# Two modulated attention-convolution layers, with dense then routed-expert feed-forward

A Trainium2 kernel in Tile, and a series of changes to it. Each change is traced through the code, then its result is given.

The kernel carries 256 tokens, held in `x_sb` as two tiles of 128 rows, through two layers of modulation, normalisation, attention with a convolution branch, and a feed-forward, which in the second layer is a routed mixture of eight experts. The SP queue loads the weights listed in `plan` in its order: entries with a count are split into `hi` and `lo` halves by ScalarE and VectorE and used by `mm3`, while entries with count 0 are read raw through `whole`. In `moe` two lanes of experts are interleaved in `units`, and each pass of the loop does the gate and up products of one unit and then the down product of the unit before it. A wide expert uses the whole output height, and a narrow one runs groups of 32 tokens in four 32-partition strips in `streams`. Tile inserts the semaphores and hands out the slots, and the expert loop sits under `tc.manual_schedule()`.

## The inputs

The reference program's inputs, by name, type and shape:

~~~text
x: float32 [1, 256, 1024]
c: float32 [1, 1024]
w_ada: float32 [2, 1024, 6144]
b_ada: float32 [2, 6144]
norm_mix_g: float32 [2, 1024]
norm_ffn_g: float32 [2, 1024]
w_in: float32 [2, 1024, 2560]
w_out: float32 [2, 1024, 1024]
conv_w: float32 [2, 31, 1, 512]
conv_b: float32 [2, 512]
conv_ln_g: float32 [2, 512]
conv_ln_b: float32 [2, 512]
q_norm_g: float32 [2, 64]
k_norm_g: float32 [2, 64]
rel_bias: float32 [2, 8, 257]
ffn_w_gate: float32 [1, 1024, 2816]
ffn_w_up: float32 [1, 1024, 2816]
ffn_w_down: float32 [1, 2816, 1024]
moe_w_router: float32 [1, 1024, 8]
moe_b_router: float32 [1, 8]
moe_w_gate: float32 [1, 8, 1024, 3584]
moe_w_up: float32 [1, 8, 1024, 3584]
moe_w_down: float32 [1, 8, 3584, 1024]
~~~

## The kernel

This version passes the check below. Parts that the changes do not touch are left out, as marked.

~~~python
import math
from contextlib import ExitStack
import concourse.bass as bass
import concourse.tile as tile
from concourse import mybir
from concourse.masks import make_identity
from concourse._compat import with_exitstack
F32 = mybir.dt.float32
F32R = mybir.dt.float32r
I32 = mybir.dt.int32
U32 = mybir.dt.uint32
AF = mybir.ActivationFunctionType
ALU = mybir.AluOpType
AX = mybir.AxisListType
P = 128
D = 1024
S = 256
NT = 2
KT = 8
H = 8
HD = 64
CW = 31
NE = 8
NPE = (15, 19)
FILL = (1, 1, 1, 0, 1, 10)
NDVE = 9
PT0 = (52, 13, 23, 22)
PT1 = (29, 49, 15, 36)
RAW = 9
AUX = 29
SPARE8 = (0, 10, 11)
SPARE4 = (1, 6, 8)
EARLY = 7
CAPS = (3, 4, 3, 3, 3, 2, 2, 2)
LANES = (0, 2, 1, 3), (5, 4, 6, 7)
STAGGER = 3
NR = NE - 1
EPS = 1e-6
NORM = D ** 0.5 / -8192.0
NEG = -1e30
G = 2048
N_FFC = 11
N_FFD = 5
N_GU = 14
N_DN = 7
PUMP0 = (4, 8, 2, 6, 5, 10, 1, 32, 5, 6, 9, 60, 23)
PUMP1 = (0, 10, 5, 7, 2, 0, 11, 24, 13, 7, 13, 30, 34)
@with_exitstack
def kernel_body(ctx, tc, x, cvec, wada, bada, wga, wqkv, wout, wfgu, wfd, wfd2,
                      wmgu, wmd, cols, bias, wrt, brt, out):
    nc = tc.nc
    PSUM = bass.MemoryType.PSUM
    const = ctx.enter_context(tc.tile_pool(name="const", bufs=1))
    rawp = ctx.enter_context(tc.tile_pool(name="raw", bufs=RAW))
    hip = ctx.enter_context(tc.tile_pool(name="hip", bufs=3))
    lop = ctx.enter_context(tc.tile_pool(name="lop", bufs=3))
    sm = ctx.enter_context(tc.tile_pool(name="sm", bufs=4))
    pacc = ctx.enter_context(tc.tile_pool(name="pacc", bufs=4, space=PSUM))
    pb = ctx.enter_context(tc.tile_pool(name="pb", bufs=4, space=PSUM))
    def bank(name):
        return pb.tile([P, 512], F32, tag="b", name=name)
    def accbank(name):
        return pacc.tile([P, 512], F32, tag="acc", name=name)
    pools, bufs = {}, {}
    def sized(tag):
        def f(name, shape, dt=F32):
            return pools["wk"].tile(shape, dt, tag=tag, name=name, bufs=bufs[tag])
        return f
    a8, a4, a2 = sized("a8"), sized("a4"), sized("a2")
    x_sb = const.tile([P, NT, D], F32, name="x_sb")
    c_sb = const.tile([P, KT], F32, name="c_sb")
    nc.sync.dma_start(c_sb, cvec)
    bada_sb = const.tile([P, 96], F32, name="bada_sb")
    cols_sb = const.tile([P, cols.shape[1]], F32, name="cols_sb")
    wrt_sb = const.tile([P, KT, NE], F32, name="wrt_sb")
    brt_sb = const.tile([P, NE], F32, name="brt_sb")
    def small_loads():
        nc.sync.dma_start(bada_sb, bada)
        nc.sync.dma_start(x_sb, x)
        nc.sync.dma_start(cols_sb, cols)
    COL = {}
# ... lines 82 to 87 left out
    ident = const.tile([P, P], F32, name="ident")
    make_identity(nc, ident)
    ones_m = const.tile([P, P], F32, tag="ones_m", name="ones_m")
    nc.gpsimd.memset(ones_m, 1.0 / 512.0)
    ones_1 = const.tile([P, P], F32, name="ones_1")
    nc.gpsimd.memset(ones_1, 1.0)
    tri = const.tile([P, P], F32, name="tri")
    nc.gpsimd.affine_select(tri, ones_1, pattern=[[1, P]], compare_op=ALU.is_gt, fill=0.0,
                            base=0, channel_multiplier=-1)
    iota_f = const.tile([P, P], F32, name="iota_f")
    nc.gpsimd.iota(iota_f, pattern=[[1, P]], base=1, channel_multiplier=0,
                   allow_small_or_imprecise_dtypes=True)
    cs = const.tile([P, KT], F32, name="cs")
    nc.scalar.activation(cs, c_sb, AF.Silu)
    crep = const.tile([P, KT, 32], F32, tag="crep", name="crep")
    nc.vector.tensor_copy(crep, cs[:, :, None].to_broadcast([P, KT, 32]))
    def load(ap, n=4096, mk=lambda s: (rawp, "raw", G)):
        raw = []
        for h in range(n // G):
            src = ap[h] if isinstance(ap, list) else ap[:, h * G:h * G + G]
            pool, tag, w = mk(h)
            raw.append([])
            for o_ in range(0, G, w):
                r = pool.tile([P, w], F32, tag=tag, name="raw", bufs=bufs.get(tag))
                nc.sync.dma_start(r, src[:, o_:o_ + w])
                raw[-1].append(r)
        return raw
    def half_hi(raw, s):
        hi = hip.tile([P, G], F32R, tag="hi", name="hi")
        ps = raw[s // G]
        for i, r in enumerate(ps):
            w = G // len(ps)
            nc.scalar.activation(hi[:, i * w:(i + 1) * w], r, AF.Copy)
        return hi
    def half_lo(raw, s, hi):
        lo = lop.tile([P, G], F32R, tag="lo", name="lo")
        ps = raw[s // G]
        for i, r in enumerate(ps):
            w = slice(i * G // len(ps), (i + 1) * G // len(ps))
            nc.vector.tensor_tensor(lo[:, w], r, hi[:, w].bitcast(F32), op=ALU.subtract)
        return lo
    plan = []
    for l in range(2):
        first = (wqkv[l, 0], wga[l, 0]) if l else (wga[l, 0], wqkv[l, 0])
        plan += [(w, 4096) for w in (*first, wqkv[l, 1], wga[l, 1], wqkv[l, 2])]
        plan += [(wout[l, 1], 0), (wout[l, 0], 4096)]
        if l == 0:
            gu = [(wfgu[c], 4096) for c in range(N_FFC)]
            dn = [(wfd[c], 4096) for c in range(N_FFD)]
            plan.append(gu[0])
            for i in range(N_FFD):
                plan += gu[2 * i + 1:2 * i + 3] + [dn[i]]
            plan.append((wfd2, 2048))
    first_gu = len(plan)
    runs = [[(e, c) for e in lane for c in range(N_DN)] for lane in LANES]
    units = runs[0][:STAGGER]
    for u in zip(runs[0][STAGGER:], runs[1]):
        units += u
    units += runs[1][-STAGGER:]
    after = {e: n for lane in LANES for e, n in zip(lane, lane[1:])}
    order = {0: 0}
    def of_slot(w, e, *parts):
        def f(c, h):
            v = w[0, c] if e == 0 else w[bass.ds(order[e], 1), c].rearrange("o p n -> (o p) n")
            return v[:, h * G:h * G + G]
        return lambda: [f(*p) for p in parts]
    def wide(e):
        return CAPS[e] == 4
    def down_chunk(e, c):
        return of_slot(wmd, e, (c, 0), (c, 1)), 4096 if wide(e) else 0
    for i, (e, c) in enumerate(units):
        parts = [[(2 * c + a, h) for h in range(2)] for a in range(2)]
        plan += [(of_slot(wmgu, e, *p), 4096 if wide(e) else 0) for p in (parts if wide(e) else zip(*parts))]
        if i:
            plan.append(down_chunk(*units[i - 1]))
    plan.append(down_chunk(*units[-1]))
    halves = [(k, s) for k, (_, n) in enumerate(plan) for s in range(0, n, G)]
    limit = [sum(k < first_gu for k, _ in halves)]
    raws, his, los, used = [], [], [], [0]
    def need(k):
        while len(raws) <= min(k, len(plan) - 1):
            i = len(raws)
            ap, n = plan[i]
            def mk(h):
                m = 2 * (i - first_gu) + h
                if m in SPARE8:
                    return pools["wk"], "a8", G
                if m in SPARE4:
                    return pools["wk"], "a4", G // 2
                if i >= first_gu and not any(n_ for _, n_ in plan[i - 6:i + 3]):
                    at = m % 15
                    return ((rawp, "raw", G), (hip, "hi", G), (lop, "lo", G))[(at >= 9) + (at >= 12)]
                return rawp, "raw", G
            raws.append(load(ap() if callable(ap) else ap, n or 4096, mk))
    def ahead(nhi, nlo=None, pre=True):
        for _ in range(nhi):
            if len(his) < limit[0]:
                k, s = halves[len(his)]
                need(k + pre)
                his.append(half_hi(raws[k], s))
            else:
                need(len(raws) + pre)
        for _ in range(nhi if nlo is None else nlo):
            if len(los) < limit[0]:
                k, s = halves[len(los)]
                los.append(half_lo(raws[k], s, his[len(los)]))
    def blk(la=2, pre=True):
        i = used[0]
        used[0] += 1
        ahead(max(0, i + 1 + la - len(his)), max(0, i + 1 + la - len(los)), pre)
        return his[i], los[i]
    def whole(lead=1):
        k = [i for i, (_, n) in enumerate(plan) if n == 0][wholes[0]]
        wholes[0] += 1
        need(k + lead)
        def rows(h, i):
            r = raws[k][h]
            n = 4 // len(r)
            return r[i // n][:, i % n * 512:i % n * 512 + 512]
        return rows
    wholes = [0]
    def split_act(f, hi, lo):
        nc.scalar.activation(hi, f, AF.Copy)
        nc.vector.tensor_tensor(lo, f, hi.bitcast(F32), op=ALU.subtract)
    def mm3(o_, a, b, first, last):
        nc.tensor.matmul(o_, a[1], b[0], start=first, stop=False)
        nc.tensor.matmul(o_, a[0], b[0], start=False, stop=False)
        nc.tensor.matmul(o_, a[0], b[1], start=False, stop=last)
    def rsqrt(v, shape, tag, between=lambda: None):
        y = sm.tile(shape, F32, tag=tag + "y", name="rs_y", bufs=2)
        t = sm.tile(shape, F32, tag=tag + "t", name="rs_t", bufs=2)
# ... lines 219 to 229 left out
    vcol = const.tile([P, 2, 12, 4], F32, name="vcol")
# ... lines 231 to 233 left out
    def ada_view(raw):
        w = [r.rearrange("p (j c) -> p j c", j=KT // 2) for r, in raw]
        return lambda j: w[j // 4][:, j % 4]
    def ada_load():
        i = len(ada_raw)
        if i < len(ada_order):
            ada_raw.append(load(wada[ada_order[i]]))
    def ada_rows(l, ch, ps):
        rows = const.tile([P, P], F32, tag="rows", name="rows", bufs=2)
        nc.scalar.activation(rows, ps[:, 0:P], AF.Copy)
        ada_flush()
        ada_pend.append((l, ch, rows))
    def ada(pre=True, after=None):
        i = ada_done[0]
        ada_done[0] += 1
# ... lines 249 to 262 left out
    def ada_next(n):
        for _ in range(min(n, len(ada_order) - ada_done[0])):
            ada()
    def ada_through(n):
        ada_next(n - ada_done[0])
        ada_flush()
    def ada_flush():
        while ada_pend:
            l, ch, rows = ada_pend.pop()
            ps = bank("ps_adat")
            nc.tensor.transpose(ps[:, 0:P], rows, ident)
            r = (l * 12 + ch) * 4
            nc.vector.tensor_tensor(vcol[:, l, ch, :], ps[:, 0:P:32], bada_sb[:, r:r + 4], op=ALU.add)
    def ada_steps(l, chs):
        steps, ws, accs = [], {}, {}
        def fetch(ch):
            if ch in chs:
                ws[ch] = ada_view(load(wada[l, ch]))
# ... lines 281 to 291 left out
        def total(ch):
            ps = bank("ps_adas")
            for g in range(4):
                nc.tensor.matmul(ps[32 * g:32 * g + 32, 0:P], ones_1[:, 0:32], accs[ch][:, g * P:(g + 1) * P],
                                 start=True, stop=True)
            ada_rows(l, ch, ps)
# ... lines 298 to 302 left out
        return steps, lambda: total(chs[-1])
    def bcast(col, name, between=lambda: None):
        dst = a4(name, [P, D])
        dgs = [a2("dg", [P, 4, P]) for i in range(2)]
        for i, dg in enumerate(dgs):
            nc.vector.tensor_tensor(dg, ident[:, None, :].to_broadcast([P, 4, P]),
                                    col[:, 4 * i:4 * i + 4, None].to_broadcast([P, 4, P]), op=ALU.mult)
        between()
        for i, dg in enumerate(dgs):
            ps = bank("ps_bc")
            nc.tensor.matmul(ps, ones_1, dg.rearrange("p a s -> p (a s)"), start=True, stop=True)
            nc.scalar.activation(dst[:, i * 512:(i + 1) * 512], ps, AF.Copy)
        return dst
    def vec(l, v):
        return vcol[:, l, 2 * v:2 * v + 2, :].rearrange("p a b -> p (a b)")
    def scale_col(l, v, ng, name):
        a = const.tile([P, KT], F32, name=name)
        for q in range(2):
            s = slice(4 * q, 4 * q + 4)
            nc.vector.scalar_tensor_tensor(a[:, s], vec(l, v)[:, s], 1.0, ng[:, s], op0=ALU.add, op1=ALU.mult)
        return a
    def norm_sq(t, st=None, hfs=(0, 1)):
        xn, ss = st or (a4("xn", [P, D]), sm.tile([P, 2], F32, tag="ss", name="ss"))
        for hf in hfs:
            sl = slice(hf * 512, hf * 512 + 512)
            nc.scalar.activation(xn[:, sl], x_sb[:, t, sl], AF.Square, accum_out=ss[:, hf:hf + 1])
        return xn, ss
    def norm_rs(*ss):
        v, y, w = [[sm.tile([P, 1], F32, tag=tag, name=tag, bufs=3) for _ in ss] for tag in ("ssv", "ny", "nt")]
# ... lines 332 to 344 left out
        return y
    def norm_scale(t, xn, y, act=False):
        if act:
            nc.vector.tensor_scalar(y, y, NORM, None, op0=ALU.mult)
            nc.scalar.activation(xn, x_sb[:, t, :], AF.Identity, scale=y)
        else:
            nc.vector.tensor_scalar(xn, x_sb[:, t, :], y, NORM, op0=ALU.mult, op1=ALU.mult)
    def norm_trans(xn, mk):
        pss = []
        for q in range(2):
            ps = mk("ps_t").rearrange("p (j s) -> p j s", j=4)
            for j in range(4):
                nc.tensor.transpose(ps[:, j, :], xn[:, (4 * q + j) * P:(4 * q + j + 1) * P], ident)
            pss.append(ps)
        return pss
# ... lines 360 to 371 left out
    def norm_hi(fj, t, q, dst):
        ts, js = slice(t * P, (t + 1) * P), slice(4 * q, 4 * q + 4)
        if len(dst) == 2:
            nc.scalar.activation(dst[0][:, js, ts], fj, AF.Copy)
    def norm_lo(fj, t, q, dst):
        ts, js = slice(t * P, (t + 1) * P), slice(4 * q, 4 * q + 4)
        if len(dst) == 2:
            nc.vector.tensor_tensor(dst[1][:, js, ts], fj, dst[0][:, js, ts].bitcast(F32), op=ALU.subtract)
    def norm_dst():
        return a8("hThi", [P, KT, S], F32R), a8("hTlo", [P, KT, S], F32R)
    def residual(ps, g_bc, t, hf):
        tmp = a2("res", [P, 512])
        nc.vector.tensor_tensor(tmp, ps, g_bc[:, hf * 512:hf * 512 + 512], op=ALU.mult)
        xs = x_sb[:, t, hf * 512:hf * 512 + 512]
        nc.vector.tensor_tensor(xs, xs, tmp, op=ALU.add)
    def close_block(acc, g_bc, mm, A, B, dst, fill):
        st = {}
        def res(t):
            for hf in range(2):
                residual(acc[t][hf], g_bc, t, hf)
                st[t] = norm_sq(t, st.get(t), (hf,))
        def mod(t, q, dve):
            f[t, q] = norm_mod(p[t][q], t, q, A, B, dst, dve)
        def his(t):
            for q in range(2):
                norm_hi(f[t, q], t, q, dst)
        def los(t):
            for q in range(2):
                norm_lo(f[t, q], t, q, dst)
# ... lines 401 to 422 left out
    def proj(w, hhi, hlo, bk, h, js=range(4), tiles=range(NT)):
        for j in js:
            for t in tiles:
                ts, k = slice(t * P, (t + 1) * P), 4 * h + j
                mm3(bk[t], (hhi[:, k, ts], hlo[:, k, ts]), [v[:, j * 512:j * 512 + 512] for v in w],
                    k == 0, k == KT - 1)
    def ga(w, hhi, hlo, ps=None, parts=((0, range(KT)), (1, range(KT)))):
        if ps is None:
            ps = bank("ps_ga").rearrange("p (a s) -> p a s", a=2)
        whi, wlo = (v.rearrange("p (a j c) -> p a j c", a=2, j=KT) for v in w)
        for a, js in parts:
            for j in js:
                mm3(ps[:, a, :], (whi[:, a, j, :], wlo[:, a, j, :]), (hhi[:, j, :], hlo[:, j, :]),
                    j == 0, j == KT - 1)
        return ps
    def mix(l, late, close, hhi, hlo, head=None):
# ... lines 439 to 456 left out
        def tap():
            pump(1)
        diags, cvp = [], []
        ptaps = list(range(CW - NPE[l], CW))
        def diag():
            if ptaps:
                dg = a4("dgc", [P, 8, P])
                for k in range(min(8, len(ptaps))):
                    i = ptaps.pop(0)
                    nc.scalar.activation(dg[:, k, :], ident, AF.Copy, scale=cw[:, 3, i:i + 1])
                    diags.append((dg[:, k, :], i))
        def pe_taps(n):
            for dg, i in diags[:n]:
                nc.tensor.matmul(cvp[0][:, 0:S], dg, zp[:, 3, i:i + S], start=i == CW - NPE[l], stop=i == CW - 1)
            del diags[:n]
        def pe_done():
            if NPE[l] == CW:
                nc.scalar.activation(cv[:, 3, :], cvp[0][:, 0:S], AF.Identity, bias=COL["cb", l][:, 3:4])
            elif NPE[l]:
                nc.vector.tensor_tensor(cv[:, 3, :], cv[:, 3, :], cvp[0][:, 0:S], op=ALU.add)
        def pt(i):
            pump((PUMP0, PUMP1)[l][i])
        def glu(a, ps):
            sg = a2("sg", [P, S])
            nc.scalar.activation(sg, ps[:, 0], AF.Sigmoid)
            nc.vector.tensor_tensor(zp[:, a, CW - 1:], ps[:, 1], sg, op=ALU.mult)
            taps[a] = list(range(CW - NPE[l] if a == 3 else CW))
        def qk_norm(bk):
            ss = sm.tile([P, NT, H], F32, tag="qss", name="qss")
# ... lines 486 to 489 left out
            v = sm.tile([P, NT, H], F32, tag="qssv", name="qssv")
# ... lines 491 to 497 left out
        def qk_trans(qh, g, name):
            xT = a4(name, [P, 4, S])
            for t in range(NT):
                ps = bank("ps_qt").rearrange("p (a s) -> p a s", a=4)
                for a in range(4):
                    nc.tensor.transpose(ps[:, a, :], qh[t][:, 2 * a:2 * a + 2, :].rearrange("p h d -> p (h d)"), ident)
                nc.scalar.activation(xT[:, :, t * P:(t + 1) * P], ps, AF.Copy, scale=g)
            return xT
        rden = [sm.tile([P, H], F32, tag="rden", name="rden") for _ in range(NT)]
# ... lines 507 to 517 left out
        def soft_max(qt, h0, hg, bk):
            nk = (qt + 1) * P
            s_sb = a4("s_sb", [P, hg, nk])
            nm = sm.tile([P, hg], F32, tag="nm", name="nm")
# ... lines 522 to 525 left out
            den = sm.tile([P, hg], F32, tag="den", name="den")
# ... lines 527 to 552 left out
        def att_out(qt):
            o_sb = a2("o_sb", [P, H, HD])
            nc.vector.tensor_tensor(o_sb, po[qt], rden[qt][:, :, None].to_broadcast([P, H, HD]), op=ALU.mult)
            ps = bank("ps_ot").rearrange("p (a s) -> p a s", a=4)
            for a in range(4):
                nc.tensor.transpose(ps[:, a, :], o_sb[:, 2 * a:2 * a + 2, :].rearrange("p h d -> p (h d)"), ident)
            return ps
        def att_evac(qt, ps):
            nc.scalar.activation(yf[:, :, qt * P:(qt + 1) * P], ps, AF.Copy)
# ... lines 562 to 569 left out
        def ln_var(sq):
# ... lines 571 to 575 left out
            v = sm.tile([P, NT], F32, tag="lnv", name="lnv")
# ... lines 577 to 581 left out
            return dg
        def ln_apply(dg):
            ps = bank("ps_r")
            nc.tensor.matmul(ps[:, 0:S], ones_1, dg.rearrange("p t s -> p (t s)"), start=True, stop=True)
# ... lines 586 to 593 left out
        def out_att(w, ks):
            for k in ks:
                for t in range(NT):
                    for hf in range(2):
                        nc.tensor.matmul(acc[t][hf], yf[:, k, t * P:(t + 1) * P],
                                         w(k // 2, 2 * (k % 2) + hf),
                                         start=k == 0, stop=False)
        def out_conv(w, t, ks):
            for k in ks:
                for hf in range(2):
                    o_ = (k % 2) * D + hf * 512
                    mm3(acc[t][hf], (yhi[:, k, t * P:(t + 1) * P], ylo[:, k, t * P:(t + 1) * P]),
                        [v[:, o_:o_ + 512] for v in w[k // 2]], False, k == 3)
# ... lines 607 to 637 left out
        T = a8("T", [P, H, S])
# ... lines 639 to 666 left out
        warm = sm.tile([P, 1], F32, tag="warm", name="warm")
# ... lines 668 to 724 left out
        def down(w, h, i, t, hf, first, last):
            for k in range(2):
                o_ = k * D + hf * 512
                mm3(acc[t][hf], [v[:, 2 * i + k, t * P:(t + 1) * P] for v in h],
                    [v[:, o_:o_ + 512] for v in w], first and k == 0, last and k == 1)
# ... lines 730 to 740 left out
        def aux():
            done[0] += 1
            n = max(0, -(-done[0] * total // AUX) - total + len(steps))
            for f in steps[:n]:
                f()
            del steps[:n]
# ... lines 747 to 779 left out
    def moe(acc, g_bc, mm, A, B, AW, bw):
        y = [None, None]
        oh = const.tile([P, 2, NT, NE], F32, name="oh")
        comb = const.tile([P, NT, NE], F32, name="comb")
        mask = const.tile([P, NT, NE], F32, name="mask")
        posm = const.tile([P, NT, NE], F32, name="posm")
        lg = const.tile([P, NT, NE], F32, name="lg")
        m8 = const.tile([P, NT, 8], F32, name="m8")
        i8 = const.tile([P, NT, 8], U32, name="i8")
        i8f = const.tile([P, NT, 8], F32, name="i8f")
        def close(t):
            ss = sm.tile([P, 2], F32, tag="ss", name="ss")
            for hf in range(2):
                residual(acc[t][hf], g_bc, t, hf)
                sq = a2("sqx", [P, 512])
                nc.scalar.activation(sq, x_sb[:, t, hf * 512:hf * 512 + 512], AF.Square, accum_out=ss[:, hf:hf + 1])
            return ss
# ... lines 797 to 813 left out
        def place(t):
            ps = bank("ps_pos")
            if t:
                nc.tensor.matmul(ps[:, 0:NE], ones_1, mask[:, 0, :], start=True, stop=False)
            nc.tensor.matmul(ps[:, 0:NE], tri, mask[:, t, :], start=not t, stop=True)
            nc.vector.scalar_tensor_tensor(posm[:, t, :], ps[:, 0:NE], 1.0, mask[:, t, :], op0=ALU.add, op1=ALU.mult)
        def shares():
            w0 = const.tile([P, NT], F32, name="w0")
            w1 = const.tile([P, NT], F32, name="w1")
# ... lines 823 to 827 left out
            for t in range(NT):
                nc.vector.tensor_scalar(comb[:, t, :], oh[:, 1, t, :], w1[:, t:t + 1], None, op0=ALU.mult)
                nc.vector.scalar_tensor_tensor(comb[:, t, :], oh[:, 0, t, :], w0[:, t:t + 1], comb[:, t, :],
                                               op0=ALU.mult, op1=ALU.add)
        def rank():
            ps = bank("ps_cnt")
            for t in range(NT):
# ... lines 835 to 864 left out
        def pick(col, n=P):
# ... lines 866 to 871 left out
            return pm
        def slot_pick(e):
            src = places if e else posm
            return pick(lambda t: src[:, t, e:e + 1], 32 * CAPS[e])
        def gather(pm, n, put):
            for q in range(2):
                ps = bank("ps_g").rearrange("p (j s) -> p j s", j=4)
# ... lines 879 to 889 left out
        def dispatch(e, pm):
            g, n = CAPS[e], 32 * CAPS[e]
            src = gates if e else comb
            if wide(e):
                xg = a8("xg", [P, 2, KT, P], F32R)
                def put(js, f):
                    nc.scalar.activation(xg[:, 0, js, :], f, AF.Copy)
                    nc.vector.tensor_tensor(xg[:, 1, js, :], f, xg[:, 0, js, :].bitcast(F32), op=ALU.subtract)
            else:
                xg = a8("xn", [P, KT, n])
                def put(js, f):
                    nc.vector.tensor_copy(xg[:, js, :], f)
            gather(pm, n, put)
            ps = bank("ps_ws")
            ws = sm.tile([P, 4], F32, tag="ws", name="ws")
            if wide(e):
                for tt in range(NT):
                    nc.tensor.transpose(ps[:, tt * P:(tt + 1) * P], pm[:, 0, tt, :], ident)
                for tt in range(NT):
                    nc.tensor.matmul(ps[:, S:S + 1], pm[:, 0, tt, :], src[:, tt, e:e + 1], start=tt == 0,
                                     stop=tt == NT - 1)
                pT = a4("pmT", [P, S], F32R)
                nc.scalar.activation(pT, ps[:, 0:S], AF.Copy)
                nc.vector.tensor_copy(ws[:, 0:1], ps[:, S:S + 1])
                return xg, pT, ws
            for t in range(g):
                for tt in range(NT):
                    for j in range(4):
                        nc.tensor.matmul(ps[32 * j:32 * j + 32, t:t + 1], pm[:, 0, tt, 32 * t:32 * t + 32],
                                         src[:, tt, e:e + 1], start=tt == 0, stop=tt == NT - 1)
            nc.vector.tensor_copy(ws[:, 0:g], ps[:, 0:g])
            pT = a4("pmT", [P, g, S], F32R)
            for b in range(0, g, 2):
                ps = bank("ps_w").rearrange("p (t s) -> p t s", t=2)
                m = min(2, g - b)
                for t in range(m):
                    for tt in range(NT):
                        for j in range(4):
                            nc.tensor.matmul(ps[32 * j:32 * j + 32, t, tt * P:(tt + 1) * P],
                                             pm[:, 0, tt, 32 * (b + t):32 * (b + t) + 32], ident, start=True, stop=True)
                nc.scalar.activation(pT[:, b:b + m, :], ps[:, 0:m, :], AF.Copy)
            return xg, pT, ws
        def banks(g, mk, name):
            return [mk(f"{name}{b}").rearrange("p (t s) -> p t s", t=2) for b in range((g + 1) // 2)]
        def streams(ps, g, x, w, first, last):
            for t in range(g):
                for j in range(4):
                    nc.tensor.matmul(ps[t // 2][32 * j:32 * j + 32, t % 2], x(t), w(j),
                                     start=first and t % 2 == 0, stop=last, skip_group_check=True)
        def gu_mm(e, between):
            g, xg = CAPS[e], disp[e][0]
            ps = [bank(f"ps_gu{b}") for b in range((g + 1) // 2)]
            if wide(e):
                for b in range(2):
                    for s in range(2):
                        w = blk(min(2, 3 - 2 * b - s))
                        for i in range(4):
                            k = 4 * s + i
                            mm3(ps[b], (xg[:, 0, k, :], xg[:, 1, k, :]), [v[:, 512 * i:512 * i + 512] for v in w],
                                k == 0, k == KT - 1)
                pv = [p_.rearrange("p (u t s) -> p t u s", t=2, u=2) for p_ in ps]
            else:
                pv = [p_.rearrange("p (t u s) -> p t u s", t=2, u=2) for p_ in ps]
                for h in range(2):
                    w = whole(3)
                    for i in range(4):
                        k = 4 * h + i
                        wk_ = [w(a, i).rearrange("p (u j s) -> p u j s", u=2, j=2) for a in range(2)]
                        streams(pv, g, lambda t: xg[:, k, 32 * t:32 * t + 32], lambda j: wk_[j // 2][:, :, j % 2],
                                k == 0, k == KT - 1)
            between()
            sg = a2("sg", [P, g, P])
            hm = a2("mh", [P, g, P])
            for b, v in enumerate(pv):
                m = min(2, g - 2 * b)
                nc.scalar.activation(sg[:, 2 * b:2 * b + m, :], v[:, 0:m, 0, :], AF.Silu)
            for b, v in enumerate(pv):
                m = min(2, g - 2 * b)
                nc.vector.tensor_tensor(hm[:, 2 * b:2 * b + m, :], v[:, 0:m, 1, :], sg[:, 2 * b:2 * b + m, :],
                                        op=ALU.mult)
            return hm
        def h_T(hm, g, split=False):
            ps = bank("ps_hT").rearrange("p (a s) -> p a s", a=4)
            for t in range(g):
                nc.tensor.transpose(ps[:, t, :], hm[:, t, :], ident)
            if split:
                hT = [a2(n, [P, g, P], F32R) for n in ("hThi", "hTlo")]
                nc.scalar.activation(hT[0], ps, AF.Copy)
                nc.vector.tensor_tensor(hT[1], ps, hT[0].bitcast(F32), op=ALU.subtract)
            else:
                hT = a2("hT", [P, g, P])
                nc.scalar.activation(hT, ps[:, 0:g, :], AF.Copy)
            return hT
        def dn_mm(e, c, hT):
            acc = accs[e]
            if wide(e):
                for hf in range(2):
                    w = blk(1 - hf)
                    for k in range(4):
                        mm3(acc[hf], (hT[0][:, k, :], hT[1][:, k, :]), [v[:, 512 * k:512 * k + 512] for v in w],
                            c == 0 and k == 0, c == N_DN - 1 and k == 3)
                return
            w = whole(3)
            pv = [p_.rearrange("p (t s) -> p t s", t=2) for p_ in acc]
            for k in range(4):
                streams(pv, CAPS[e], lambda t: hT[:, t, 32 * k:32 * k + 32],
                        lambda j: w(j // 2, k)[:, 256 * (j % 2):256 * (j % 2) + 256],
                        c == 0 and k == 0, c == N_DN - 1 and k == 3)
        def gated(e):
            g, ws = CAPS[e], disp[e][2]
            f = a4("yg", [P, g, 256])
            yh = a4("yhi", [P, g, 256], F32R)
            yl = a4("ylo", [P, g, 256], F32R)
            if wide(e):
                for hf in range(2):
                    sl = slice(2 * hf, 2 * hf + 2)
                    nc.vector.scalar_tensor_tensor(f[:, sl, :].rearrange("p t s -> p (t s)"), accs[e][hf], ws[:, 0:1],
                                                   g2_bc[:, hf * 512:hf * 512 + 512], op0=ALU.mult, op1=ALU.mult)
            else:
                for t in range(g):
                    nc.vector.scalar_tensor_tensor(f[:, t, :], accs[e][t // 2][:, 256 * (t % 2):256 * (t % 2) + 256],
                                                   ws[:, t:t + 1], g2r, op0=ALU.mult, op1=ALU.mult)
            nc.scalar.activation(yh, f, AF.Copy)
            nc.vector.tensor_tensor(yl, f, yh.bitcast(F32), op=ALU.subtract)
            return yh, yl
        def combine(e, ys, out_=None):
            pT, g = disp[e][1], CAPS[e]
            if wide(e):
                for hf in range(2):
                    sl = slice(hf * 512, hf * 512 + 512)
                    for tt in range(NT):
                        ps = bank("ps_sc")
                        for i, v in enumerate(ys):
                            nc.tensor.matmul(ps, pT[:, tt * P:(tt + 1) * P],
                                             v[:, 2 * hf:2 * hf + 2, :].rearrange("p t s -> p (t s)"),
                                             start=i == 0, stop=i == 1)
                        nc.vector.tensor_tensor(macc[:, tt, sl], macc[:, tt, sl], ps, op=ALU.add)
                return
            for b in range(0, 4, 2):
                pss = [bank(f"ps_sc{i}").rearrange("p (t s) -> p t s", t=2) for i in range(2)]
                n = 0
                for t in range(g):
                    for v in ys:
                        for tt in range(NT):
                            for i in range(2):
                                r = slice(32 * (b + i), 32 * (b + i) + 32)
                                nc.tensor.matmul(pss[i][:, tt, :], pT[r, t, tt * P:(tt + 1) * P], v[r, t, :],
                                                 start=n == 0, stop=n >= 2 * g * NT - NT, skip_group_check=True)
                            n += 1
                for i in range(2):
                    sl = slice(256 * (b + i), 256 * (b + i) + 256)
                    nc.vector.tensor_tensor(macc[:, :, sl], (macc if e else x_sb)[:, :, sl], pss[i], op=ALU.add)
                if out_:
                    out_(b // 2)
        def store(hf):
            sl = slice(hf * 512, hf * 512 + 512)
            nc.sync.dma_start(out[:, sl].rearrange("(t p) d -> p t d", p=P), macc[:, :, sl])
        def rest(e):
# ... lines 1048 to 1058 left out
            ws = sm.tile([P, 1], F32, tag="ws", name="ws")
            nc.vector.tensor_copy(ws, ps[:, 2 * P:2 * P + 1])
            acc = [accbank(f"ps_x{hf}") for hf in range(2)]
            def own(w, c):
                return [r for r, in load(w[bass.ds(e, 1), c].rearrange("o p n -> (o p) n"))]
            for c in range(N_DN):
# ... lines 1065 to 1072 left out
                for b in range(2):
                    v = pss[b].rearrange("p (u j s) -> p j u s", j=2, u=2)
                    sg = a2("sg", [P, 2, P])
                    nc.scalar.activation(sg, v[:, :, 0, :], AF.Silu)
                    nc.vector.tensor_tensor(hm[:, 2 * b:2 * b + 2, :], v[:, :, 1, :], sg, op=ALU.mult)
                hT = h_T(hm, 4)
                for hf, r in enumerate(own(wmd, c)):
                    for k in range(4):
                        nc.tensor.matmul(acc[hf], hT[:, k, :], r[:, 512 * k:512 * k + 512], start=c == 0 and k == 0,
                                         stop=c == N_DN - 1 and k == 3)
            for hf in range(2):
                sl = slice(hf * 512, hf * 512 + 512)
                f = a4("yg", [P, 512])
                nc.vector.scalar_tensor_tensor(f, acc[hf], ws, g2_bc[:, sl], op0=ALU.mult, op1=ALU.mult)
                for t in range(NT):
                    ps = bank("ps_sc")
                    nc.tensor.matmul(ps, pT[:, t, :], f, start=True, stop=True)
                    nc.vector.tensor_tensor(macc[:, t, sl], macc[:, t, sl], ps, op=ALU.add)
            for v in (posm, comb):
                nx = sm.tile([P, NT, NE], F32, tag="nx", name="nx", bufs=2)
# ... lines 1093 to 1111 left out
        ada_next(FILL[5])
        place(1)
        rt = const.tile([P, P], F32, tag="ones_m", name="rt")
        places, gates = [rt[:, o_:o_ + 16].rearrange("p (t e) -> p t e", t=NT) for o_ in (0, 16)]
        room, own_room = rt[:, 32:40], rt[:, 40:48]
        for v in sorted(set(CAPS)):
            at = [i for i in range(NE) if CAPS[i] == v]
            nc.gpsimd.memset(room[:, at[0]:at[-1] + 1], 32.0 * v)
        pm = slot_pick(0)
        shares()
        disp, accs = {0: dispatch(0, pm)}, {}
        idx_i, over_i = rank()
        ada_through(len(ada_order))
        need(first_gu + EARLY)
        yield
        with tc.manual_schedule():
            limit[0] = len(halves)
            for r in range(NR):
                order[r + 1] = nc.values_load(idx_i[0:1, r:r + 1], engines=[mybir.EngineType.SP], min_val=1, max_val=NR,
                                              skip_runtime_bounds_check_because="a rank's expert")
            g2r = const.tile([P, 256], F32, tag="crep", name="g2r")
            pend, done = None, []
            for n, (e, c) in enumerate(units):
                early = [(pe, gated(pe)) for pe in done]
                done = []
                if c == N_DN - 2 and e in after:
                    nxt = after[e]
                elif n == STAGGER - 1:
                    nxt = LANES[1][0]
                else:
                    nxt = None
                if nxt is not None:
                    pm = slot_pick(nxt)
                def between():
                    if pend and wide(pend[0]):
                        ahead(2)
                hm = gu_mm(e, between)
                if n == 1:
                    g2_bc = bcast(vec(1, 5), "g2bc")
                    dgs = [a2("dg", [P, 4, P]) for i in range(2)]
                    for i, dg in enumerate(dgs):
                        nc.vector.tensor_tensor(dg, ident[:, None, :].to_broadcast([P, 4, P]),
                                                vec(1, 5)[:, 4 * i:4 * i + 4, None].to_broadcast([P, 4, P]), op=ALU.mult)
                    ps = bank("ps_g2")
                    for j in range(4):
                        nc.tensor.matmul(ps[32 * j:32 * j + 32, 0:256], ones_1[:, 0:32],
                                         dgs[j // 2][:, 2 * (j % 2):2 * (j % 2) + 2, :].rearrange("p a s -> p (a s)"),
                                         start=True, stop=True)
                    nc.scalar.activation(g2r, ps[:, 0:256], AF.Copy)
                for pe, ys in early:
                    if pe == 0:
                        macc = a8("macc", [P, NT, D])
                    combine(pe, ys)
                if pend is not None:
                    if pend[1] == 0:
                        accs[pend[0]] = [accbank(f"ps_d{b}") for b in range((CAPS[pend[0]] + 1) // 2)]
                    dn_mm(*pend)
                    if pend[1] == N_DN - 1:
                        done.append(pend[0])
                if n + 1 < len(units) and wide(units[n + 1][0]):
                    ahead(2)
                pend = e, c, h_T(hm, CAPS[e], wide(e))
                if nxt is not None:
                    disp[nxt] = dispatch(nxt, pm)
            for pe in done:
                combine(pe, gated(pe))
            dn_mm(*pend)
            combine(pend[0], gated(pend[0]), store)
        over = nc.values_load(over_i[0:1, 0:1], min_val=0, max_val=S,
                              skip_runtime_bounds_check_because="a count of tokens")
        with tc.If(over > 0):
            nc.vector.tensor_tensor(posm, posm, own_room[:, None, :].to_broadcast([P, NT, NE]), op=ALU.subtract)
            for again in range(2):
                with tc.For_i(0, NE, 1) as e:
                    rest(e)
                nc.vector.tensor_scalar(posm, posm, float(-P), None, op0=ALU.add)
            for hf in range(2):
                store(hf)
    pools["wk"] = ctx.enter_context(tc.tile_pool(name="wk", bufs=1))
    bufs.update(a8=4, a4=7, a2=5)
    def late_mix0():
        ada_through(10)
        return scale_col(0, 4, COL["ng2", 0], "A2_0"), vec(0, 3), norm_dst(), (FILL[0], FILL[1])
    def late_ffn():
        return scale_col(1, 1, COL["ng1", 1], "A1_1"), vec(1, 0), norm_dst(), (FILL[2], FILL[3])
    def late_mix1():
        ada_through(22 - NDVE)
        A, B = scale_col(1, 4, COL["ng2", 1], "A2_1"), vec(1, 3)
        nc.vector.tensor_scalar(A, A, NORM, None, op0=ALU.mult)
        BW = a2("BW", [P, KT, NE])
        for o_, v in ((BW, B), (wrt_sb, A)):
            nc.vector.tensor_tensor(o_, wrt_sb, v[:, :, None].to_broadcast([P, KT, NE]), op=ALU.mult)
        ps = bank("ps_bw")
        nc.tensor.matmul(ps[:, 0:KT * NE], ones_1, BW.rearrange("p j e -> p (j e)"), start=True, stop=True)
        bw = const.tile([P, NE], F32, name="bw")
        nc.vector.tensor_reduce(bw, ps[:, 0:KT * NE].rearrange("p (j e) -> p e j", e=NE), axis=AX.X, op=ALU.add)
# ... lines 1208 to 1210 left out
    def keep(late):
        def f():
            r = late()
            dsts.append(r[2])
            return r
        return f
    with tc.manual_schedule():
        A1 = const.tile([P, KT], F32, name="A1_0")
        B1 = vec(0, 0)
        dst = norm_dst()
        ada(False, small_loads)
        for l in range(2):
            qg = cols_sb[:, (l + 1) * ncol - 2:(l + 1) * ncol - 1]
            nc.vector.tensor_scalar(qg, qg, HD ** -0.5, None, op0=ALU.mult)
        xs = [norm_sq(t) for t in range(NT)]
        ys = norm_rs(*[ss for _, ss in xs])
        for t in range(NT):
            norm_scale(t, xs[t][0], ys[t], t == 0)
        pre = [norm_trans(xs[t][0], accbank) for t in range(NT)]
        def first_norm(q):
            sl = slice(4 * q, 4 * q + 4)
# ... lines 1232 to 1267 left out
        def close_mix1(*args):
            layer2.append(moe(*args))
            next(layer2[0])
        mix(1, late_mix1, close_mix1, *dsts[1])
    next(layer2[0], None)
def _layout(np, inp):
# ... lines 1274 to 1297 left out
    for l in range(2):
        cols += [f["norm_mix_g"][l].reshape(KT, P).T, f["norm_ffn_g"][l].reshape(KT, P).T,
# ... lines 1300 to 1302 left out
                 np.tile(f["q_norm_g"][l], 2)[:, None], np.tile(f["k_norm_g"][l], 2)[:, None]]
# ... lines 1304 to 1309 left out
def kernel(**inputs):
# ... lines 1311 to 1315 left out
    for name, a in _layout(np, inputs).items():
        arrays[f"in_{name}"] = a
        args.append(nc.dram_tensor(f"in_{name}", a.shape, mybir.dt.from_np(a.dtype), kind="ExternalInput").ap())
    args.append(nc.dram_tensor("out", (S, D), F32, kind="ExternalOutput").ap())
# ... lines 1320 to 1324 left out
~~~

## The check

Each version is built for the chip and then run in the instruction-level simulator with its race detector on. The run must end, and the outputs must be finite and agree with the reference within bounds. A version can fail by a data race (a PSUM bank conflict among them), a semaphore race, a deadlock, NaN or inf, wrong values, a read of memory that it has not written, or a refusal by the build. The simulator fills memory that was never written with NaN and refuses most reads of bytes that still belong to an earlier tile. Tile gives a tile its slot at its first write; tiles of one tag take their slots in the order in which the code first writes them, while other ready work may be reordered; a deadlock over slots is found when the kernel is built.

## Change 1, to the kernel above

~~~diff
--- before.py
+++ after.py
@@ -973,9 +973,9 @@
             for t in range(g):
                 nc.tensor.transpose(ps[:, t, :], hm[:, t, :], ident)
             if split:
-                hT = [a2(n, [P, g, P], F32R) for n in ("hThi", "hTlo")]
-                nc.scalar.activation(hT[0], ps, AF.Copy)
-                nc.vector.tensor_tensor(hT[1], ps, hT[0].bitcast(F32), op=ALU.subtract)
+                hT = a4("hT", [P, 2, g, P], F32R)
+                nc.scalar.activation(hT[:, 0], ps, AF.Copy)
+                nc.vector.tensor_tensor(hT[:, 1], ps, hT[:, 0].bitcast(F32), op=ALU.subtract)
             else:
                 hT = a2("hT", [P, g, P])
                 nc.scalar.activation(hT, ps[:, 0:g, :], AF.Copy)
@@ -986,7 +986,7 @@
                 for hf in range(2):
                     w = blk(1 - hf)
                     for k in range(4):
-                        mm3(acc[hf], (hT[0][:, k, :], hT[1][:, k, :]), [v[:, 512 * k:512 * k + 512] for v in w],
+                        mm3(acc[hf], (hT[:, 0, k, :], hT[:, 1, k, :]), [v[:, 512 * k:512 * k + 512] for v in w],
                             c == 0 and k == 0, c == N_DN - 1 and k == 3)
                 return
             w = whole(3)
~~~

The split hidden activations of a wide expert move from two `a2` tiles, `hThi` and `hTlo`, into one `a4` tile `hT`, which `dn_mm` indexes by half. Two things are to be checked: whether the seven `a4` slots suffice, in first-write order, with `hT` held until `dn_mm` beside `pmT`, `g2bc` and the `gated` tiles, and whether each `mm3` operand in `dn_mm` reads the half that `h_T` wrote.

Tag `a4` has 7 slots. `g2bc` takes one at n = 1, and `rest` reads it after the loop. Wide expert 1 has units n = 25, 27, … 37. Expert 4 has its last unit at n = 30, and expert 6 is dispatched at the end of n = 28. At n = 31 `dn_mm` finishes expert 4, then `h_T` writes `hT` for unit (1, 3). Unit n = 32 opens with `gated(4)`. Held by then are `g2bc`, that `hT`, and `pmT` of 4, 1 and 6: five. `yg` and `yhi` make seven; `ylo` needs an eighth.

`yg` is released by the subtraction that writes `ylo`. `yhi` and `pmT` of 4 are released by `combine(4)`, which reads `ylo`. `hT` is released by `dn_mm(*pend)`, written after that `combine`, and under `tc.manual_schedule()` the matmuls are issued in the order written. `g2bc` and the other two `pmT` are read later still. The circle is closed.

In `dn_mm`, `hT[:, 0, k, :]` is the ScalarE copy and `hT[:, 1, k, :]` its remainder, as `mm3` expects, but the build stops before that matters.

Verdict: it deadlocks.

Result: the version deadlocked.

~~~text
DeadlockException: Deadlock detected!
Tile ylo_10507 (needed by I-10512, InstTensorTensor from kernel.py::1013) is waiting for a slot of tag 'a4' of pool 'wk' (bufs=7); all of that tag's slots are held by g2bc_5298, hT_10502, pmT_10056, pmT_7586, pmT_8830, yg_10505, yhi_10506.
Tile hi_10680 (needed by I-10681, InstActivation from kernel.py::120) is waiting for a slot of tag 'hi' (without tag= or offset=, a tile's tag is its name) of pool 'hip' (bufs=3); all of that tag's slots are held by hi_10586, hi_10588, hi_10678.
Tile raw_10762 (needed by I-10763, InstDMACopy from kernel.py::112) is waiting for a slot of tag 'raw' (without tag= or offset=, a tile's tag is its name) of pool 'raw' (bufs=9); all of that tag's slots are held by raw_10445, raw_10447, raw_10514, raw_10516, raw_10550, raw_10552, raw_10693, raw_10695, raw_10760.
[cut]
~~~

## Change 2, to the kernel above

~~~diff
--- before.py
+++ after.py
@@ -32,7 +32,7 @@
 SPARE4 = (1, 6, 8)
 EARLY = 7
 CAPS = (3, 4, 3, 3, 3, 2, 2, 2)
-LANES = (0, 2, 1, 3), (5, 4, 6, 7)
+LANES = (0, 1, 2, 3), (5, 6, 4, 7)
 STAGGER = 3
 NR = NE - 1
 EPS = 1e-6
@@ -157,7 +157,7 @@
         return of_slot(wmd, e, (c, 0), (c, 1)), 4096 if wide(e) else 0
     for i, (e, c) in enumerate(units):
         parts = [[(2 * c + a, h) for h in range(2)] for a in range(2)]
-        plan += [(of_slot(wmgu, e, *p), 4096 if wide(e) else 0) for p in (parts if wide(e) else zip(*parts))]
+        plan += [(of_slot(wmgu, e, *p), 4096 if wide(e) else 0) for p in parts]
         if i:
             plan.append(down_chunk(*units[i - 1]))
     plan.append(down_chunk(*units[-1]))
@@ -949,14 +949,29 @@
                                 k == 0, k == KT - 1)
                 pv = [p_.rearrange("p (u t s) -> p t u s", t=2, u=2) for p_ in ps]
             else:
-                pv = [p_.rearrange("p (t u s) -> p t u s", t=2, u=2) for p_ in ps]
-                for h in range(2):
+                pv = [p_.rearrange("p (t m a s) -> p t m a s", t=2, m=2, a=4) for p_ in ps]
+                for m in range(2):
                     w = whole(3)
-                    for i in range(4):
-                        k = 4 * h + i
-                        wk_ = [w(a, i).rearrange("p (u j s) -> p u j s", u=2, j=2) for a in range(2)]
-                        streams(pv, g, lambda t: xg[:, k, 32 * t:32 * t + 32], lambda j: wk_[j // 2][:, :, j % 2],
-                                k == 0, k == KT - 1)
+                    for k in range(KT):
+                        wk_ = w(k // 4, k % 4).rearrange("p (a j s) -> p j a s", a=4, j=4)
+                        streams([v[:, :, m] for v in pv], g, lambda t: xg[:, k, 32 * t:32 * t + 32],
+                                lambda j: wk_[:, j], m == 0 and k == 0, k == KT - 1)
+                between()
+                sg = a2("sg", [P, g, P])
+                hm = a2("mh", [P, g, P])
+                pv, sv, hv = ([v.rearrange("p (t m s) -> p t m s", t=n, m=2) for v in vs]
+                              for vs, n in ((ps, 2), ([sg.rearrange("p t s -> p (t s)")], g),
+                                            ([hm.rearrange("p t s -> p (t s)")], g)))
+                for b, v in enumerate(pv):
+                    n = min(2, g - 2 * b)
+                    nc.scalar.activation(sv[0][:, 2 * b:2 * b + n], v[:, 0:n, :, 0:64], AF.Silu)
+                for b, v in enumerate(pv):
+                    n = min(2, g - 2 * b)
+                    nc.vector.tensor_tensor(hv[0][:, 2 * b:2 * b + n], v[:, 0:n, :, 64:128],
+                                            sv[0][:, 2 * b:2 * b + n], op=ALU.mult)
+                hT = a2("hT", [P, g, P])
+                nc.vector.transpose(hT.rearrange("p t s -> p (t s)"), hm.rearrange("p t s -> p (t s)"))
+                return hT
             between()
             sg = a2("sg", [P, g, P])
             hm = a2("mh", [P, g, P])
@@ -968,7 +983,9 @@
                 nc.vector.tensor_tensor(hm[:, 2 * b:2 * b + m, :], v[:, 0:m, 1, :], sg[:, 2 * b:2 * b + m, :],
                                         op=ALU.mult)
             return hm
-        def h_T(hm, g, split=False):
+        def h_T(hm, g, split=False, narrow=False):
+            if narrow:
+                return hm
             ps = bank("ps_hT").rearrange("p (a s) -> p a s", a=4)
             for t in range(g):
                 nc.tensor.transpose(ps[:, t, :], hm[:, t, :], ident)
~~~

It reorders `LANES`, plans narrow `wmgu` loads by chunk, and has narrow `gu_mm` return a vector-transposed `hT`, with a `narrow` exit in `h_T`. Two things are to be checked: whether the tile that `dn_mm` receives through the `h_T` call has hidden rows on its partitions in `wmd` order, and whether the loads and tile slots can be served in first-write order under the new `LANES`.

`"p (a j s) -> p j a s"` gives strip `j` columns `32 * j` to `32 * j + 31` of each 128-column block, and `streams` puts token r on partition `32 * j + r`. So `hm[32 * j + r, t, 32 * b + s]` is hidden row `32 * j + s` of block b. The Trainium skill ("VectorE: DVE Perf Modes") says the vector transpose works on separate 32×32 blocks, so `hT[32 * j + s, t, 32 * b + r]` already has hidden rows on partitions, as `dn_mm` reads them at k = b.

The caller still writes `h_T(hm, CAPS[e], wide(e))`. `narrow` keeps its default False, so `nc.tensor.transpose(ps[:, t, :], hm[:, t, :], ident)` turns that tile again. Partition `32 * b + r` now carries block and token, and `dn_mm` contracts it against `wmd` rows.

`plan` is built from `units`, so loads follow the new `LANES`, and hand-overs keep their n. There `a4` needs `g2bc`, three `pmT`, `yg`, `yhi` and `ylo`: seven of 7. `a2` takes a wide `hThi` and `hTlo`, `pm`, `sg` and `mh`: five of 5, with `sg` read for the last time before `hT` is written. Slots are served; every narrow expert's output is wrong.

Verdict: it gives wrong values.

Result: the version gave wrong values.

~~~text
output 0 (1, 256, 1024): relative error 5.359e-01 (under 2e-2 is asked for); farthest at (0, 113, 242): -15.570760726928711 for 9.245935440063477
~~~

## Change 3, to the kernel above

~~~diff
--- before.py
+++ after.py
@@ -1124,59 +1124,58 @@
         ada_through(len(ada_order))
         need(first_gu + EARLY)
         yield
-        with tc.manual_schedule():
-            limit[0] = len(halves)
-            for r in range(NR):
-                order[r + 1] = nc.values_load(idx_i[0:1, r:r + 1], engines=[mybir.EngineType.SP], min_val=1, max_val=NR,
-                                              skip_runtime_bounds_check_because="a rank's expert")
-            g2r = const.tile([P, 256], F32, tag="crep", name="g2r")
-            pend, done = None, []
-            for n, (e, c) in enumerate(units):
-                early = [(pe, gated(pe)) for pe in done]
-                done = []
-                if c == N_DN - 2 and e in after:
-                    nxt = after[e]
-                elif n == STAGGER - 1:
-                    nxt = LANES[1][0]
-                else:
-                    nxt = None
-                if nxt is not None:
-                    pm = slot_pick(nxt)
-                def between():
-                    if pend and wide(pend[0]):
-                        ahead(2)
-                hm = gu_mm(e, between)
-                if n == 1:
-                    g2_bc = bcast(vec(1, 5), "g2bc")
-                    dgs = [a2("dg", [P, 4, P]) for i in range(2)]
-                    for i, dg in enumerate(dgs):
-                        nc.vector.tensor_tensor(dg, ident[:, None, :].to_broadcast([P, 4, P]),
-                                                vec(1, 5)[:, 4 * i:4 * i + 4, None].to_broadcast([P, 4, P]), op=ALU.mult)
-                    ps = bank("ps_g2")
-                    for j in range(4):
-                        nc.tensor.matmul(ps[32 * j:32 * j + 32, 0:256], ones_1[:, 0:32],
-                                         dgs[j // 2][:, 2 * (j % 2):2 * (j % 2) + 2, :].rearrange("p a s -> p (a s)"),
-                                         start=True, stop=True)
-                    nc.scalar.activation(g2r, ps[:, 0:256], AF.Copy)
-                for pe, ys in early:
-                    if pe == 0:
-                        macc = a8("macc", [P, NT, D])
-                    combine(pe, ys)
-                if pend is not None:
-                    if pend[1] == 0:
-                        accs[pend[0]] = [accbank(f"ps_d{b}") for b in range((CAPS[pend[0]] + 1) // 2)]
-                    dn_mm(*pend)
-                    if pend[1] == N_DN - 1:
-                        done.append(pend[0])
-                if n + 1 < len(units) and wide(units[n + 1][0]):
+        limit[0] = len(halves)
+        for r in range(NR):
+            order[r + 1] = nc.values_load(idx_i[0:1, r:r + 1], engines=[mybir.EngineType.SP], min_val=1, max_val=NR,
+                                          skip_runtime_bounds_check_because="a rank's expert")
+        g2r = const.tile([P, 256], F32, tag="crep", name="g2r")
+        pend, done = None, []
+        for n, (e, c) in enumerate(units):
+            early = [(pe, gated(pe)) for pe in done]
+            done = []
+            if c == N_DN - 2 and e in after:
+                nxt = after[e]
+            elif n == STAGGER - 1:
+                nxt = LANES[1][0]
+            else:
+                nxt = None
+            if nxt is not None:
+                pm = slot_pick(nxt)
+            def between():
+                if pend and wide(pend[0]):
                     ahead(2)
-                pend = e, c, h_T(hm, CAPS[e], wide(e))
-                if nxt is not None:
-                    disp[nxt] = dispatch(nxt, pm)
-            for pe in done:
-                combine(pe, gated(pe))
-            dn_mm(*pend)
-            combine(pend[0], gated(pend[0]), store)
+            hm = gu_mm(e, between)
+            if n == 1:
+                g2_bc = bcast(vec(1, 5), "g2bc")
+                dgs = [a2("dg", [P, 4, P]) for i in range(2)]
+                for i, dg in enumerate(dgs):
+                    nc.vector.tensor_tensor(dg, ident[:, None, :].to_broadcast([P, 4, P]),
+                                            vec(1, 5)[:, 4 * i:4 * i + 4, None].to_broadcast([P, 4, P]), op=ALU.mult)
+                ps = bank("ps_g2")
+                for j in range(4):
+                    nc.tensor.matmul(ps[32 * j:32 * j + 32, 0:256], ones_1[:, 0:32],
+                                     dgs[j // 2][:, 2 * (j % 2):2 * (j % 2) + 2, :].rearrange("p a s -> p (a s)"),
+                                     start=True, stop=True)
+                nc.scalar.activation(g2r, ps[:, 0:256], AF.Copy)
+            for pe, ys in early:
+                if pe == 0:
+                    macc = a8("macc", [P, NT, D])
+                combine(pe, ys)
+            if pend is not None:
+                if pend[1] == 0:
+                    accs[pend[0]] = [accbank(f"ps_d{b}") for b in range((CAPS[pend[0]] + 1) // 2)]
+                dn_mm(*pend)
+                if pend[1] == N_DN - 1:
+                    done.append(pend[0])
+            if n + 1 < len(units) and wide(units[n + 1][0]):
+                ahead(2)
+            pend = e, c, h_T(hm, CAPS[e], wide(e))
+            if nxt is not None:
+                disp[nxt] = dispatch(nxt, pm)
+        for pe in done:
+            combine(pe, gated(pe))
+        dn_mm(*pend)
+        combine(pend[0], gated(pend[0]), store)
         over = nc.values_load(over_i[0:1, 0:1], min_val=0, max_val=S,
                               skip_runtime_bounds_check_because="a count of tokens")
         with tc.If(over > 0):
~~~

It takes the expert loop of `moe` out of `tc.manual_schedule()`, leaving its instructions otherwise unchanged, so that Tile schedules them. Two things are to be checked: whether the tiles of `raw`, `hi`, `lo`, `a2`, `a4`, `a8` and the PSUM pools can all get slots without a circular wait under that scheduling, and whether the `start` matmul in `streams` and `combine` stays ahead of the others sharing its bank.

Tiles of one tag get slots in code order; only other ready work moves. Code order has enough, as the kernel above passes with it under `tc.manual_schedule()`: at a hand-over `a4` holds `g2bc`, three `pmT`, `yg`, `yhi` and `ylo`, seven of 7; at a dispatch `a8` holds `macc` and three gathered inputs, four of 4; `acc` holds at most two banks for each of two lanes, four of 4. Loads made ahead wait only for readers of earlier entries, which need no later load. Now take the unissued instruction that is first in that workable order. Its inputs and the readers that free its slot are issued, and no later tile of its tag can have taken the slot. It is ready, so no circle forms.

`streams` sets `start=first and t % 2 == 0`, and t = 1 uses the other 256 columns of the bank; the narrow path of `combine` starts at `n == 0` only. The Trainium skill ("PSUM — Partial Sum Buffer") says a start clears the whole bank's bits in the written quadrants. Tile keeps the matmuls into one bank of one tile in code order, so the start stays first. Later matmuls find clear bits, overwrite once, then add.

Verdict: it passes the check.

Result: the version passed the check.
